# A change to a kernel

A Trainium2 kernel in Tile. Each change is traced through the code before it is run; then its result is given, and at the end why.

## The inputs

From the reference program:

~~~python
D_MODEL = 1024
BATCH = 1
SEQ = 256
DEPTH = 2
GRID_W = 64
CTX_LEN = 256
N_MIXERS = 2
N_A_LAYERS = (DEPTH + N_MIXERS - 1) // N_MIXERS
N_B_LAYERS = DEPTH // N_MIXERS
NORM_EPS = 1e-6
N_MOD = 6
CONV_W = 4
CONV_PAD = (2, 1)
LRU_WIDTH = D_MODEL
LRU_HEADS = 4
LRU_BLOCK = LRU_WIDTH // LRU_HEADS
LRU_C = 8.0
DN_QK_HEADS = 8
DN_V_HEADS = 16
DN_HEAD_K = 128
DN_HEAD_V = 128
DN_KEY_DIM = DN_QK_HEADS * DN_HEAD_K
DN_VAL_DIM = DN_V_HEADS * DN_HEAD_V
DN_CONV_DIM = 2 * DN_KEY_DIM + DN_VAL_DIM
DN_IN_DIM = DN_CONV_DIM + DN_VAL_DIM + 4 * DN_V_HEADS
DN_CHUNK = 64
D_FF = -(-8 * D_MODEL // (3 * 256)) * 256
kernel_name = 'hybrid_rglru_gdn_prefix_ctx_dit'
_drawn_inputs = setup_inputs
def setup_inputs(seed: int = 0) -> dict:
    key = jax.random.key(seed)
    ks = jax.random.split(key, 26)
    f32 = jnp.float32
    D = D_MODEL
    def nrm(k, shape, scale):
        return scale * jax.random.normal(k, shape, f32)
    lam_u = jax.random.uniform(ks[12], (N_A_LAYERS, 2, LRU_WIDTH), f32, 0.9, 0.999)
    lam_a = lam_u ** (1.0 / LRU_C)
    dt = jnp.exp(jax.random.uniform(ks[17], (N_B_LAYERS, 2, DN_V_HEADS), f32, math.log(1e-3), math.log(1e-1)))
    return {
        'x': nrm(ks[0], (BATCH, SEQ, D), 1.0),
        'c': nrm(ks[1], (BATCH, D), 1.0),
        'ctx': nrm(ks[2], (BATCH, CTX_LEN, D), 1.0),
        'c_ctx': nrm(ks[3], (D,), 1.0),
        'ada_w': nrm(ks[4], (DEPTH, D, N_MOD * D), D ** -0.5),
        'ada_b': nrm(ks[5], (DEPTH, N_MOD * D), 0.01),
        'norm_g': 1.0 + nrm(ks[6], (DEPTH, 2, D), 0.02),
        'final_norm_g': 1.0 + nrm(ks[7], (D,), 0.02),
        'rg_w_in': nrm(ks[8], (N_A_LAYERS, D, 2 * LRU_WIDTH), D ** -0.5),
        'rg_b_in': nrm(ks[9], (N_A_LAYERS, 2 * LRU_WIDTH), 0.01),
        'rg_conv_w': nrm(ks[10], (N_A_LAYERS, CONV_W, LRU_WIDTH), CONV_W ** -0.5),
        'rg_conv_b': nrm(ks[11], (N_A_LAYERS, LRU_WIDTH), 0.01),
        'rg_gate_w': nrm(ks[13], (N_A_LAYERS, 2, 2, LRU_HEADS, LRU_BLOCK, LRU_BLOCK), LRU_BLOCK ** -0.5),
        'rg_gate_b': nrm(ks[14], (N_A_LAYERS, 2, 2, LRU_WIDTH), 0.01),
        'rg_lambda': jnp.log(lam_a) - jnp.log1p(-lam_a),
        'rg_w_out': nrm(ks[15], (N_A_LAYERS, LRU_WIDTH, D), LRU_WIDTH ** -0.5),
        'rg_b_out': nrm(ks[16], (N_A_LAYERS, D), 0.01),
        'dn_w_in': nrm(ks[18], (N_B_LAYERS, D, DN_IN_DIM), D ** -0.5),
        'dn_conv_w': nrm(ks[19], (N_B_LAYERS, CONV_W, DN_CONV_DIM), CONV_W ** -0.5),
        'dn_a_log': jnp.log(jax.random.uniform(ks[20], (N_B_LAYERS, 2, DN_V_HEADS), f32, 1.0, 16.0)),
        'dn_dt_bias': dt + jnp.log(-jnp.expm1(-dt)),
        'dn_norm_w': 1.0 + nrm(ks[21], (N_B_LAYERS, DN_HEAD_V), 0.02),
        'dn_w_out': nrm(ks[22], (N_B_LAYERS, DN_VAL_DIM, D), DN_VAL_DIM ** -0.5),
        'ffn_w_gu': nrm(ks[23], (DEPTH, D, 2 * D_FF), D ** -0.5),
        'ffn_w_down': nrm(ks[24], (DEPTH, D_FF, D), D_FF ** -0.5),
    }
def setup_inputs(seed=0):
    import zlib
    import numpy as np
    out = dict(_drawn_inputs(seed))
    spreads = {}
    factors = {'norm_g': 2.731,
     'final_norm_g': 8.211,
     'rg_gate_b': 8.0,
     'rg_b_out': 40.124,
     'dn_norm_w': 26.935}
    for name, (base, spread) in spreads.items():
        noise = np.random.default_rng([zlib.crc32(name.encode()), seed]).standard_normal(out[name].shape)
        drawn = base * np.exp(spread * noise) if base else spread * noise
        out[name] = __import__('jax').numpy.asarray(drawn.astype(out[name].dtype))
    for name, factor in factors.items():
        out[name] = (out[name] * factor).astype(out[name].dtype)
    return out
~~~

## The kernel

This version passes the check below. Parts that the changes do not touch are left out, as marked.

~~~python
from contextlib import ExitStack
from itertools import count
import heapq
import numpy as np
import concourse.bass as bass
import concourse.tile as tile
from concourse import mybir
from concourse._compat import with_exitstack
F32 = mybir.dt.float32
F32R = mybir.dt.float32r
AF = mybir.ActivationFunctionType
OP = mybir.AluOpType
PSUM = bass.MemoryType.PSUM
DRAM = bass.MemoryType.DRAM
D = 1024
NK = 8
EPS = 1e-6
FF = 22
NQK = 8
NV = 16
_SM = {}
_o = 0
# ... lines 23 to 26 left out
SM_COLS = _o
NB = {"raw": 3, "whi": 2, "wlo": 2, "t2k": 6}
# ... lines 29 to 54 left out
TUNE = dict(ev=2000, a=0, e=0, n=0, l=0, p=0, c=0, z=10000, stay=(100, 0), lo=0, g0=4, g1=5)
# ... lines 56 to 72 left out
    def ap(self):
        return _AP(self, (), self.sh)
class _AP:
    def __init__(self, tile_, ops, sh):
        self.t, self.ops, self.sh = tile_, ops, sh
        self.dt = tile_.dtype
    @property
    def shape(self):
        return self.sh.shape
    def _with(self, op, sh):
        r = _AP(self.t, self.ops + (op,), sh)
        r.dt = self.dt
        return r
    def __getitem__(self, idx):
        idx = idx if isinstance(idx, tuple) else (idx,)
        sidx = idx
        if not self.t.dram and isinstance(idx[0], slice) and idx[0] != slice(None):
            a, b = idx[0].start or 0, 128 if idx[0].stop is None else idx[0].stop
            sidx = (slice(a // 32, -(-b // 32)),) + idx[1:]
        return self._with(("get", idx), self.sh[sidx])
    def rearrange(self, pattern, **sizes):
        return self._with(("rearrange", pattern, sizes), _shuffle(self.sh, pattern, sizes))
    def to_broadcast(self, shape):
        lead = self.sh.shape[0]
        return self._with(("bcast", list(shape)), np.broadcast_to(self.sh, [lead] + list(shape[1:])))
    def bitcast(self, dt):
        r = self._with(("bitcast", dt), self.sh)
        r.dt = dt
        return r
    def raw(self, offset, ap):
        return self._with(("raw", offset, ap), self.sh)
    def blocks(self):
        m = np.zeros(self.t.nblk, dtype=bool)
        m[(self.sh // self.t.unit).ravel()] = True
        return np.flatnonzero(m)
# ... lines 108 to 121 left out
    def free(self):
        return int(np.prod(self.sh.shape[1:]))
class _Op:
    __slots__ = ("alts", "args", "kw", "tiles", "deps", "prio", "idx", "bytes", "succ", "ndep", "ready", "fin", "rows")
_TABLE = {"Tanh": 7, "Exp": 1, "Gelu_apprx_tanh": 2, "Silu": 4, "Sqrt": 8}
_TABLE_SETS = (1, 2, 4, 8)
class _Pool:
    count = 0
    def __init__(self, rec, guard, psum=False, dram=False, bufs=1):
        _Pool.count += 1
        self.uid, self.rec, self.guard, self.psum, self.dram, self.bufs = _Pool.count, rec, guard, psum, dram, bufs
        self.pool = guard.__enter__()
    def tile(self, shape, dtype, tag=None, bufs=None, name=None):
        return _Tile(self, shape, dtype, tag, bufs or self.bufs, name, self.dram).ap()
    def close(self):
        self.rec.flush()
        self.guard.__exit__(None, None, None)
class _Engine:
    def __init__(self, rec, name, real):
        self._rec, self._name, self._real = rec, name, real
    def __getattr__(self, method):
        fn = getattr(self._real, method)
        return lambda *a, **k: self._rec.add(self._name, method, fn, a, k)
_PLAN = None
class Recorder:
    DMA_RATE = 360.0
    DMA_LATENCY = 2000
    TICK, TICK_COLUMNS = 10240 / 3, 3060
    LATENCY = {"PE": {"PE": 0, "DVE": 196, "ACT": 197, "POOL": 224, "SP": 200},
# ... lines 151 to 154 left out
    def __init__(self, tc, nc):
        self.tc, self.nc = tc, nc
        self.ops, self.bias = [], 0
        self.base = 0
        self.T, self.V, self.S = (_Engine(self, n, e) for n, e in
                                  (("PE", nc.tensor), ("DVE", nc.vector), ("ACT", nc.scalar)))
        self.G, self.sync = _Engine(self, "POOL", nc.gpsimd), _Engine(self, "SP", nc.sync)
        self.log = []
    def _any(self, *alts):
        eng = {"ACT": self.S, "DVE": self.V, "POOL": self.G}
        self.add_any([(e, m, getattr(eng[e]._real, m), a, k) for e, m, a, k in alts])
    def copy(self, out, in_):
        self._any(("ACT", "activation", (out, in_, AF.Copy), {}), ("DVE", "tensor_copy", (out, in_), {}))
    def scaled(self, out, in_, scale):
        self._any(("ACT", "activation", (out, in_, AF.Copy), {"scale": scale}),
                  ("DVE", "tensor_scalar", (out, in_, scale, None, OP.mult), {}))
    def affine(self, out, in_, scale, bias):
        self._any(("ACT", "activation", (out, in_, AF.Identity), {"scale": scale, "bias": bias}),
                  ("DVE", "tensor_scalar", (out, in_, scale, bias, OP.mult, OP.add), {}))
    def plus(self, out, in_, bias):
        self._any(("ACT", "activation", (out, in_, AF.Identity), {"bias": bias}),
                  ("DVE", "tensor_scalar", (out, in_, bias, None, OP.add), {}))
    def tt(self, out, a, b, op):
        self._any(("DVE", "tensor_tensor", (out, a, b, op), {}), ("POOL", "tensor_tensor", (out, a, b, op), {}))
    @staticmethod
    def mark(ap):
        return np.unique(ap.t.writer[ap.blocks()]).tolist()
    def pool(self, psum=False, dram=False, bufs=1, **kw):
        if psum:
            kw["space"] = PSUM
        if dram:
            kw["space"] = DRAM
        return _Pool(self, self.tc.tile_pool(bufs=bufs, **kw), psum, dram, bufs)
# ... lines 188 to 228 left out
    def add(self, eng, method, fn, a, k):
        self.add_any([(eng, method, fn, a, k)])
    def add_any(self, alts):
        _, method, _, a, k = alts[0]
        after = k.pop("after", ())
# ... lines 234 to 285 left out
    def flush(self):
# ... lines 287 to 322 left out
        def offer(op):
            t0 = op.ready
            for t in op.tiles:
                if t.at is None:
                    waiting.setdefault(t, []).append(op)
                    return
                t0 = max(t0, t.at)
            for e in op.alts:
                heapq.heappush(fut[e], (t0, op.prio, op.idx))
        def grant(key, now):
            q = fifo.get(key)
            while q and free[key] > 0:
                t = q.pop(0)
                free[key] -= 1
                t.at = now
                for op in waiting.pop(t, []):
                    offer(op)
# ... lines 340 to 347 left out
        while done < len(ops):
# ... lines 349 to 385 left out
            def bank_free(op, e):
                return max((f + self.LATENCY[x][e] for t in op.tiles if t.psum for x, f in t.used.items() if x != e),
                           default=0.0)
            wait = bank_free(op, e)
            if len(op.alts) > 1:
                other = min((max(clock[x], bt, bank_free(op, x)) + op.alts[x][0], x) for x in op.alts if x != e)
                if other[0] < max(clock[e], wait) + cost and not (avail[other[1]] and avail[other[1]][0] < (p, i)):
                    heapq.heappush(fut[e], (max(other[0] - cost, bt + 50), p, i))
                    continue
# ... lines 395 to 397 left out
            if e == "PE":
# ... lines 399 to 405 left out
                columns += work
            if e == "ACT" and tab and not tab & table:
                others = [(p2, i2) for p2, i2 in avail[e] if p2 < p + 400 and ops[i2 - base].fin is None
                          and len(ops[i2 - base].alts) == 1
                          and (not ops[i2 - base].alts[e][1] or ops[i2 - base].alts[e][1] & table)]
                if others:
                    x = min(others)
# ... lines 413 to 416 left out
                    cost, tab = op.alts[e][:2]
                if tab and not tab & table:
                    table = next(s for s in _TABLE_SETS if tab & s)
                    cost += 1283
# ... lines 421 to 429 left out
            order.append((e, op))
            if _PLAN is not None:
                _PLAN.append((len(self.log), e, clock[e] - cost, cost, op))
            done += 1
            for s in op.succ:
                lat = max(self.LATENCY[e][x] for x in s.alts)
                s.ready = max(s.ready, fin + (0 if op.bytes else lat))
                s.ndep -= 1
                if not s.ndep:
                    offer(s)
            for t in op.tiles:
                t.left -= 1
                t.last = max(t.last, fin)
                if not t.left and not t.dram:
                    free[t.key] += 1
                    grant(t.key, t.last + (220 if t.psum else 130))
        self.log.append((max(clock.values()), dict(clock)))
        real = lambda x: x.real() if isinstance(x, _AP) else x
        for e, op in order:
            for x in list(op.args) + list(op.kw.values()):
                if isinstance(x, _AP) and x.t.real is None:
                    t = x.t
                    t.real = t.pool.pool.tile(t.shape, t.dtype, tag=t.tag, bufs=t.bufs, name=t.name)
# ... lines 453 to 460 left out
def hybrid_block(ctx: ExitStack, tc: tile.TileContext, I, out, dbg=None):
    nc = tc.nc
    ctx.enter_context(tc.manual_schedule())
    R = Recorder(tc, nc)
    T, V, S, G, sync = R.T, R.V, R.S, R.G, R.sync
    dbg = dbg or {}
    def dump(name, ap):
        if name in dbg:
            sync.dma_start(out=dbg[name], in_=ap)
    cp = R.pool(name="consts")
    wp = R.pool(name="weights")
    hp = R.pool(name="hpool")
    tp = R.pool(name="temps")
    ps_pool = R.pool(name="psum", psum=True)
    cur = {"small": tp, "bg": [], "turn": 0, "wide": True, "hold": (), "late": (), "quota": 1000}
    banks = {"mm": 2, "ta": 1, "tr": 2, "st": 3}
    def bank(tag, name="ps"):
        if tag == "mm" and cur["wide"]:
            tag = ("mm", "tr", "st", "mm", "st", "tr", "st")[cur["turn"] % 7]
            cur["turn"] += 1
        return ps_pool.tile([128, 512], F32, tag=tag, bufs=banks[tag], name=name)
    def tmp(cols=512, dt=F32, name="tmp", tag="t2k", bufs=NB["t2k"]):
        t = tp.tile([128, 512], dt, tag=tag, bufs=bufs, name=name)
        return t[:, :cols] if cols != 512 else t
    def small(shape, name, tag=None, bufs=2):
        return cur["small"].tile(shape, F32, tag=tag or name, bufs=bufs, name=name)
    sm = cp.tile([128, SM_COLS], F32, name="sm")
    sync.dma_start(out=sm, in_=I["small"])
    def P(name):
        o, w = _SM[name]
        return sm[:, o:o + w]
    xp = R.pool(name="xpool")
    x = xp.tile([128, NK, 512], F32, name="x", tag="gn", bufs=2)
    sync.dma_start(out=x[:, :, 0:256], in_=I["ctxT"])
    sync.dma_start(out=x[:, :, 256:512], in_=I["xT"])
    dr = R.pool(name="dr", dram=True)
    x2d = dr.tile([128, NK, 256], F32, name="x2d")
    ident = cp.tile([128, 128], F32, name="ident")
    G.memset(ident, 0.0)
    G.affine_select(out=ident, in_=ident, pattern=[[-1, 128]], compare_op=OP.not_equal, fill=1.0, base=0,
                    channel_multiplier=1)
    ones = cp.tile([128, 128], F32, name="ones")
    G.memset(ones, 1.0)
    ncol = cp.tile([128, 1], F32, name="ncol")
    G.memset(ncol, 1.0 / (32 * D))
    nhalf = cp.tile([128, 16], F32, name="nhalf")
    G.memset(nhalf, -0.5)
    cs = cp.tile([128, NK, 32], F32, name="cs")
    G.memset(cs, 0.0)
    S.activation(cs[:, :, 0:2], P("c").rearrange("p (v k) -> p k v", v=2), AF.Silu)
    def raw_load(src, cols=1024):
        r = wp.tile([128, 1024], F32, tag="raw", bufs=NB["raw"], name="raw")
        sync.dma_start(out=r[:, :cols], in_=src, after=cur["hold"])
        return r
    def weight(src, cols=1024):
        r = raw_load(src, cols)
        hi = wp.tile([128, 1024], F32R, tag="whi", bufs=NB["whi"], name="whi")
        lo = wp.tile([128, 1024], F32R, tag="wlo", bufs=NB["wlo"], name="wlo")
        R.copy(hi[:, :cols], r[:, :cols])
        (R.tt if cur["wide"] or TUNE["lo"] else G.tensor_tensor)(lo[:, :cols], r[:, :cols], hi[:, :cols].bitcast(F32),
                                                                 OP.subtract)
        return hi, lo
    early = []
    def ahead(*srcs):
        early.extend(weight(src) for src in srcs)
    def mm3(ps, wh, wl, xh, xl, start, stop):
        T.matmul(ps, wh, xh, start=start, stop=False)
        T.matmul(ps, wh, xl, start=False, stop=False)
        T.matmul(ps, wl, xh, start=False, stop=stop)
    def split(src, hi, lo):
        R.copy(hi, src)
        R.tt(lo, src, hi.bitcast(F32), OP.subtract)
    mods = {}
    def ada_steps(l, m):
        if l not in mods:
            mods[l] = cp.tile([128, 6, NK, 2], F32, name=f"mod{l}")
        ps = bank("ta", "ps_ada")
        for k in range(NK):
            r = next(cur["araw"])
            sync.dma_start(out=r, in_=I["ada_w"][l, m, k], after=cur["late"])
            for g in range(4):
                T.matmul(ps[32 * g:32 * g + 32, 0:256], cs[:, k, :], r[:, 256 * g:256 * g + 256],
                         start=(k == 0), stop=(k == NK - 1))
            if k < NK - 1:
                yield
        ev = tmp(256, name="ada_ev")
        S.activation(ev, ps[:, 0:256], AF.Copy)
        pt = bank("ta", "ps_adat")
        for t in range(2):
            T.transpose(pt[:, 128 * t:128 * t + 128], ev[:, 128 * t:128 * t + 128], ident)
        b = P("ada_b")[:, (l * 6 + m) * 8:(l * 6 + m) * 8 + 8]
        V.tensor_tensor(mods[l][:, m].rearrange("p (g t) v -> p g t v", t=2),
                        pt[:, 0:256].rearrange("p (t g c) -> p g t c", t=2, g=4)[:, :, :, 0:2],
                        b.rearrange("p (g t o) -> p g t o", t=2, o=1).to_broadcast([128, 4, 2, 2]), OP.add)
        yield
    def ada(l, m):
        for _ in ada_steps(l, m):
            pass
    def ada_later(l, *ms):
        cur["bg"] += [ada_steps(l, m) for m in ms]
    def bg_step(n=1):
        cur["quota"] -= n
        while n and cur["bg"] and cur["quota"] >= 0:
            if next(cur["bg"][0], "end") == "end":
                cur["bg"].pop(0)
            else:
                n -= 1
    def bg_drain():
        cur["quota"] = 1000
        while cur["bg"]:
            bg_step()
    def gain(l, which, m):
        a = cp.tile([128, NK, 2], F32, name=f"gain{l}{which}")
        o = (l * 2 + which) * 8
        V.scalar_tensor_tensor(a, mods[l][:, m], 1.0,
                               P("norm_g")[:, o:o + 8].rearrange("p (k o) -> p k o", o=1).to_broadcast([128, NK, 2]),
                               OP.add, OP.mult)
        return a
    def rstd(xs, n):
        ps = bank("mm", "ps_ss")
        for k in range(NK):
            sq = tmp(n, name="sq")
            c0 = 0
            for ap in xs(k):
                w = ap.shape[-1]
                S.activation(sq[:, c0:c0 + w], ap, AF.Square)
                c0 += w
            g = k % 4
            T.matmul(ps[32 * g:32 * g + 32, 0:n], ones[:, 0:32], sq, start=(k < 4), stop=(k >= 4))
        s1 = tmp(n, name="s1")
        S.activation(s1, ps[:, 0:n], AF.Copy)
        nb = n // 128
        p2 = bank("mm", "ps_ms")
        for c in range(nb):
            T.matmul(p2[:, c:c + 1], s1[:, 128 * c:128 * c + 128], ncol, start=True, stop=True)
        ms = small([128, 4], "ms")
        V.tensor_scalar(ms[:, 0:nb], p2[:, 0:nb], EPS, None, OP.add)
        rs = small([128, 4], "rs")
        G.tensor_tensor(rs[:, 0:nb], ms[:, 0:nb], nhalf[:, 0:nb], OP.pow)
        dg = tmp(n, name="dg")
        V.tensor_tensor(dg.rearrange("p (c i) -> p c i", i=128),
                        ident.rearrange("p (o i) -> p o i", o=1).to_broadcast([128, nb, 128]),
                        rs[:, 0:nb].rearrange("p (c o) -> p c o", o=1).to_broadcast([128, nb, 128]), OP.mult)
        p3 = bank("mm", "ps_rs")
        T.matmul(p3[:, 0:n], ones, dg, start=True, stop=True)
        return p3
    def lift(k, c, xg, bias, hh, hl):
        R.plus(hh[:, k, c], xg, bias)
        if k % 2:
            h = tmp(xg.shape[-1], name="h")
            R.plus(h, xg, bias)
            R.tt(hl[:, k, c], h, hh[:, k, c].bitcast(F32), OP.subtract)
        else:
            V.scalar_tensor_tensor(hl[:, k, c], xg, bias, hh[:, k, c].bitcast(F32), OP.add, OP.subtract)
    def normed(xs, n, r, gn, shift, hh, hl):
        for k in range(NK):
            xg = tmp(n, name="xg")
            c0 = 0
            for ap, v in xs(k):
                c = slice(c0, c0 + ap.shape[-1])
                V.scalar_tensor_tensor(xg[:, c], ap, gn[:, k, v:v + 1], r[:, c], OP.mult, OP.mult)
                lift(k, c, xg[:, c], shift[:, k, v:v + 1], hh, hl)
                c0 = c.stop
    def both(t):
        return lambda k: [(t[:, k, 0:256], 1), (t[:, k, 256:512], 0)]
    m0 = R.pool(name="mix0")
    ring = xp.tile([128, 4, 1024], F32, name="ring", tag="gn", bufs=2)
    ring2 = m0.tile([128, 4, 1024], F32, name="ring2", tag="ol", bufs=1)
    chunks = [(ring, ring2)[i // 4 % 2][:, i % 4, :] for i in range(16)]
    cur["araw"] = iter(chunks)
    r0 = rstd(lambda k: [x[:, k, :]], 512)
    xns = []
    xall = m0.tile([128, NK, 512], F32, name="xall", tag="oh", bufs=1)
    for k in range(NK):
        xn = xall[:, k, :]
        V.tensor_tensor(xn, x[:, k, :], r0, OP.mult)
        xns.append(xn)
    ada(0, 1)
    ada(0, 0)
    g01 = gain(0, 0, 1)
    cur["hold"] = R.mark(chunks[11])
    cur["araw"] = (ring[:, i % 4, :] for i in count())
    for k in range(NK):
        for v, c in ((1, slice(0, 256)), (0, slice(256, 512))):
            R.scaled(xns[k][:, c], xns[k][:, c], g01[:, k, v:v + 1])
    def softplus(z, n, new):
        e, d, q = new(n), new(n), new(n)
        S.activation(e, z, AF.Abs)
        S.activation(e, e, AF.Exp, scale=-1.0)
        V.tensor_scalar(d, e, 2.0, None, OP.add)
        V.reciprocal(d, d)
# ... lines 652 to 663 left out
    sp2 = cp.tile([128, 16], F32, name="sp2")
    V.tensor_scalar(sp2, spl, 2.0, None, OP.mult)
    spm4 = cp.tile([128, 16], F32, name="spm4")
    V.tensor_scalar(spm4, spl, -4.0, None, OP.mult)
    gbh = cp.tile([128, 32], F32, name="gbh")
    V.tensor_scalar(gbh, P("gate_b"), 0.5, None, OP.mult)
    hh = hp.tile([128, NK, 512], F32R, name="hh", tag="hh")
    hl = hp.tile([128, NK, 512], F32R, name="hl", tag="hl")
    for k in range(NK):
        for v, c in ((1, slice(0, 256)), (0, slice(256, 512))):
            lift(k, c, xns[k][:, c], mods[0][:, 0, k, v:v + 1], hh, hl)
    cur["late"] = R.mark(hh)
    oh = m0.tile([128, NK, 512], F32R, name="oh", tag="oh", bufs=1)
    ol = m0.tile([128, NK, 512], F32R, name="ol", tag="ol", bufs=1)
    def product(src, n_k, xs, n, wmap=lambda w, k: w[:, 128 * k:128 * k + 128]):
        wh, wl = early.pop(0) if early else weight(src)
        bg_step()
        ps = bank("mm", "ps_mm")
        for k in range(n_k):
            a, b = xs(k)
            mm3(ps[:, 0:n], wmap(wh, k), wmap(wl, k), a, b, k == 0, k == n_k - 1)
        return ps
    hx = lambda k: (hh[:, k, :], hl[:, k, :])
    U = {}
    def rg_u(h):
        for j in range(2):
            t = 2 * h + j
            ps = product(I["rg_w_in"][t], NK, hx, 512)
            up = m0.tile([128, 2, 259], F32, tag="upad", bufs=2, name="up")
            G.memset(up[:, :, 0:2], 0.0)
            G.memset(up[:, :, 258:259], 0.0)
            S.activation(up[:, :, 2:258], ps.rearrange("p (s t) -> p s t", s=2), AF.Identity,
                         bias=P("b_in")[:, t:t + 1])
            u = m0.tile([128, 512], F32, tag="u", bufs=4, name="u")
            u3 = u.rearrange("p (s t) -> p s t", s=2)
            cw = P("conv_w")
            V.tensor_scalar(u3, up[:, :, 0:256], cw[:, t:t + 1], P("conv_b")[:, t:t + 1], OP.mult, OP.add)
            for i in range(1, 4):
                V.scalar_tensor_tensor(u3, up[:, :, i:i + 256], cw[:, 8 * i + t:8 * i + t + 1], u3, OP.mult, OP.add)
            uh = m0.tile([128, 512], F32R, tag="uh", bufs=4, name="uh")
            ul = m0.tile([128, 512], F32R, tag="ul", bufs=4, name="ul")
            split(u, uh, ul)
            U[t] = (u, uh, ul)
    Y = {}
    def rg_y(h):
        for j in range(2):
            t = 2 * h + j
            ps = product(I["rg_w_in"][8 + t], NK, hx, 512)
            y = m0.tile([128, 512], F32, tag="y", bufs=3, name="y")
            S.activation(y, ps, AF.Gelu_apprx_tanh, bias=P("b_in")[:, 8 + t:9 + t])
            Y[t] = y
    H = {}
    def rg_gates(h):
        parts = []
        for d in range(2):
            wh, wl = weight(I["rg_gate_w"][h, d])
            bg_step()
            for j in range(2):
                t = 2 * h + j
                pg = []
                for g in range(2):
                    ps = bank("mm", "ps_g")
                    for k in range(2):
                        o = (g * 2 + k) * 256 + 128 * j
                        _, uh, ul = U[2 * h + k]
                        mm3(ps, wh[:, o:o + 128], wl[:, o:o + 128], uh, ul, k == 0, k == 1)
                    pg.append(ps)
                i = d * 8 + t
                tr = tmp(name="tr")
                S.activation(tr, pg[0], AF.Tanh, scale=0.5, bias=gbh[:, (d * 2) * 8 + t:(d * 2) * 8 + t + 1])
                iu = m0.tile([128, 512], F32, tag="iu", bufs=4, name="iu")
                S.activation(iu, pg[1], AF.Tanh, scale=0.5, bias=gbh[:, (d * 2 + 1) * 8 + t:(d * 2 + 1) * 8 + t + 1])
                V.scalar_tensor_tensor(iu, iu, 1.0, U[t][0], OP.add, OP.mult)
                th = tmp(name="th")
                S.activation(th, tr, AF.Tanh, scale=sp2[:, i:i + 1], bias=sp2[:, i:i + 1])
                S.activation(tr, tr, AF.Exp, scale=spm4[:, i:i + 1], bias=spm4[:, i:i + 1])
                V.scalar_tensor_tensor(th, tr, 1.0, th, OP.add, OP.mult)
                a = m0.tile([128, 512], F32, tag="a", bufs=4, name="a")
                R.affine(a, th, -1.0, 1.0)
                nv = m0.tile([128, 512], F32, tag="nv", bufs=4, name="nv")
                V.scalar_tensor_tensor(nv, th, 2.0, th, OP.subtract, OP.mult)
                parts.append((d, t, a, nv, iu))
        hs = {}
        for d, t, a, nv, iu in parts:
            S.activation(nv, nv, AF.Sqrt, scale=-0.25)
        for d, t, a, nv, iu in parts:
            R.tt(iu, nv, iu, OP.mult)
            s = nv
            if d == 0:
                V.tensor_tensor_scan(s, a, iu, 0.0, OP.mult, OP.add)
            else:
                V.tensor_tensor_scan(s[:, 255::-1], a[:, 255::-1], iu[:, 255::-1], 0.0, OP.mult, OP.add)
                V.tensor_tensor_scan(s[:, 511:255:-1], a[:, 511:255:-1], iu[:, 511:255:-1], s[:, 0:1],
                                     OP.mult, OP.add)
            hs[d, t] = s
        for j in range(2):
            t = 2 * h + j
            H[t] = (hs[0, t], hs[1, t])
    def rg_out(h):
        for j in range(2):
            t = 2 * h + j
            f, b = H[t]
            R.tt(f, f, b, OP.add)
            R.tt(f, f, Y[t], OP.mult)
            split(f, oh[:, t, :], ol[:, t, :])
    ada_later(0, 2, 3, 4)
    rg_u(0)
    rg_u(1)
    rg_gates(0)
    rg_y(0)
    rg_out(0)
    rg_u(2)
    rg_gates(1)
    rg_y(1)
    rg_out(1)
# ... lines 779 to 786 left out
    gb = cp.tile([128, NK, 2], F32, name="gb")
    V.tensor_tensor(gb, mods[0][:, 2], P("b_out").rearrange("p (k o) -> p k o", o=1).to_broadcast([128, NK, 2]),
                    OP.mult)
    for t in range(NK):
        ps = product(I["rg_w_out"][t], NK, lambda k: (oh[:, k, :], ol[:, k, :]), 512)
        y = tmp(name="yo")
        for v, c0 in ((1, 0), (0, 256)):
            R.affine(y[:, c0:c0 + 256], ps[:, c0:c0 + 256], mods[0][:, 2, t, v:v + 1], gb[:, t, v:v + 1])
        R.tt(x[:, t, :], x[:, t, :], y, OP.add)
    r1 = rstd(lambda k: [x[:, k, :]], 512)
    ahead(I["ffn_gu"][0, 0, 0], I["ffn_gu"][0, 1, 0])
    ada_later(0, 5)
    bg_step(TUNE["g0"])
    m0.close()
    def ffn(l, xs, n, r, upd, hh, hl, gn):
        normed(xs, n, r, gn, mods[l][:, 3], hh, hl)
        fp = R.pool(name=f"ffn{l}")
        if l == 0:
            ring = fp.tile([128, 2, 1024], F32, name="ring")
            cur["araw"] = ((ring, spare)[i // 2 % 2][:, i % 2, :] for i in count())
        fh = fp.tile([128, FF, n], F32R, name="fh")
        fl = fp.tile([128, FF, n], F32R, name="fl")
        for j in range(FF):
            xk = lambda k: (hh[:, k, 0:n], hl[:, k, 0:n])
            pg = product(I["ffn_gu"][l, 0, j], NK, xk, n)
            pu = product(I["ffn_gu"][l, 1, j], NK, xk, n)
            sg = tmp(n, name="sg")
            S.activation(sg, pg[:, 0:n], AF.Silu)
            V.tensor_tensor(sg, sg, pu[:, 0:n], OP.mult)
            split(sg, fh[:, j, :], fl[:, j, :])
        for t in range(NK):
            ps = bank("mm", "ps_dn")
            for c0 in range(0, FF, 8):
                w = min(8, FF - c0)
                wh, wl = weight(I["ffn_down"][l, t, :, 128 * c0:128 * (c0 + w)], 128 * w)
                bg_step()
                for k in range(w):
                    mm3(ps[:, 0:n], wh[:, 128 * k:128 * k + 128], wl[:, 128 * k:128 * k + 128],
                        fh[:, c0 + k, :], fl[:, c0 + k, :], c0 + k == 0, c0 + k == FF - 1)
            upd(t, ps)
        return fp
    dump("x1", x.rearrange("p k t -> p (k t)"))
    g02 = gain(0, 1, 4)
    ada_later(1, 0, 1, 2, 3, 4)
    cur["quota"] = 48 - TUNE["g0"] - TUNE["g1"]
    x2 = xp.tile([128, 2 * NK, 256], F32, name="x2", tag="gn", bufs=2)
    x2, spare = x2[:, 0:NK, :], x2[:, NK:, :].rearrange("p (a b) t -> p a (b t)", a=2)
    def upd0(t, ps):
        V.scalar_tensor_tensor(x[:, t, 0:256], ps[:, 0:256], mods[0][:, 5, t, 1:2], x[:, t, 0:256], OP.mult, OP.add)
        V.scalar_tensor_tensor(x2[:, t, :].rearrange("p (w r) -> p r w", r=4),
                               ps[:, 256:512].rearrange("p (r w) -> p r w", r=4), mods[0][:, 5, t, 0:1],
                               x[:, t, 256:512].rearrange("p (r w) -> p r w", r=4), OP.mult, OP.add)
# ... lines 839 to 847 left out
    fp.close()
    cur["wide"] = False
    hh = hp.tile([128, NK, 512], F32R, name="hh", tag="hh")
    hl = hp.tile([128, NK, 512], F32R, name="hl", tag="hl")
    normed(xs1, 512, r2, g11, mods[1][:, 0], hh, hl)
    dn = R.pool(name="dnet")
    cur["small"] = dn
    hx1 = lambda k: (hh[:, k, :], hl[:, k, :])
    hxl = lambda k: (hh[:, k, 256:512], hl[:, k, 256:512])
    scratch = xp.tile([128, 32, 128], F32, tag="gn", bufs=2, name="scratch")
    pieces = iter(range(32))
    def piece(n):
        return scratch[:, next(pieces), 0:n]
    phalf = dn.tile([128, 4], F32, name="phalf")
    G.memset(phalf, 0.5)
    def tri(sign):
        t = piece(128)
        G.memset(t, 1.0)
        G.affine_select(out=t, in_=t, pattern=[[sign, 128]], compare_op=OP.is_ge, fill=0.0, base=0,
                        channel_multiplier=-sign)
        return t
    ut = [tri(1), tri(-1)]
    ps = product(I["dn_w_in"][48], NK, hx1, 512)
    baT = tmp(name="baT")
    S.activation(baT[0:64, :], ps[0:64, :], AF.Copy)
    pt = bank("tr", "ps_ba")
    for c in range(4):
        T.transpose(pt[:, 64 * c:64 * c + 64], baT[0:64, 128 * c:128 * c + 128], ident[0:64, 0:64])
# ... lines 876 to 878 left out
    beta = dn.tile([128, 4, 32], F32, name="beta")
    S.activation(beta, ba[:, :, 0, :], AF.Tanh, scale=0.5)
    V.tensor_scalar(beta, beta, 0.5, 0.5, OP.mult, OP.add)
    za = piece(128).rearrange("p (c h) -> p c h", c=4)
# ... lines 883 to 888 left out
    V.scalar_tensor_tensor(ga, sp.rearrange("p (c h) -> p c h", c=4), -1.0, bc(ea), OP.mult, OP.mult)
    ps = bank("tr", "ps_gc")
    g4 = ga.rearrange("p c (d h) -> p c d h", d=2)
    for d in range(2):
        T.matmul(ps[:, 64 * d:64 * d + 64], ut[d], g4[:, :, d, :], start=True, stop=True)
    T.matmul(ps[:, 128:256], ones, ga.rearrange("p c h -> p (c h)"), start=True, stop=True)
    gc = dn.tile([128, 4, 2, 16], F32, name="gc")
    V.tensor_copy(gc, ps[:, 0:128].rearrange("p (d c h) -> p c d h", d=2, c=4))
    ngc = dn.tile([128, 4, 2, 16], F32, name="ngc")
    V.tensor_scalar(ngc, gc, -1.0, None, OP.mult)
    egl = dn.tile([128, 4, 2, 16], F32, name="egl")
    eglc = dn.tile([128, 4, 2, 16], F32, name="eglc")
# ... lines 901 to 904 left out
    negc = dn.tile([128, 4, 2, 16], F32, name="negc")
    S.activation(negc, gc, AF.Exp)
    V.tensor_scalar(negc, negc, -1.0, None, OP.mult)
    rows = dr.tile([128, 128], F32, name="rows")
    pt = bank("tr", "ps_gt")
    T.transpose(pt[:, 0:128], gc.rearrange("p c d h -> p (c d h)"), ident)
    gr = tmp(128, name="gr")
    S.activation(gr, pt[:, 0:128], AF.Copy)
    sync.dma_start(out=rows, in_=gr)
    spill = dr.tile([NQK, 128, 2, 256], F32, name="spill")
    kspill = dr.tile([NQK, 128, 512], F32, name="kspill")
    vspill = dr.tile([NQK, 2, 128, 512], F32, name="vspill")
    def conv_silu(ps, tile_i, ns, dst=None):
# ... lines 918 to 921 left out
        R.bias -= TUNE["ev"]
        R.scaled(u, ps[:, 0:256 * ns], cw[:, 64 + tile_i:65 + tile_i])
        for i in (0, 1, 3):
            o, n = slice(max(0, 2 - i), min(256, 258 - i)), slice(max(0, i - 2), min(256, 254 + i))
# ... lines 926 to 930 left out
    A = {}
    GT = {}
    def stage_a(h):
        a = A[h] = {}
        ps = product(I["dn_w_in"][8 + h], NK, hx1, 512)
        kT = a["kT"] = dn.tile([128, 512], F32, tag="kT", bufs=8, name="kT")
# ... lines 937 to 940 left out
        k = dn.tile([128, 4, 128], F32, tag="kv", bufs=2, name="k")
        R.copy(k, pt.rearrange("p (c d) -> p c d", c=4))
        ssk = small([128, 4], "ssk")
        junk = dn.tile([128, 256], F32, tag="sqq", bufs=1, name="junk")[:, 0:128]
# ... lines 945 to 952 left out
        for j in range(2):
            ps = product(I["dn_w_in"][16 + 2 * h + j], NK, hx1, 512)
            v2 = conv_silu(ps, 16 + 2 * h + j, 2)
            vp = dn.tile([128, 4, 128], F32, tag="kv", bufs=2, name="vp")
# ... lines 957 to 962 left out
        ps = product(I["dn_w_in"][h], NK, hxl, 256)
        qT = a["qT"] = dn.tile([128, 256], F32, tag="qT", bufs=5, name="qT")
        conv_silu(ps, h, 1, qT)
        sq = dn.tile([128, 256], F32, tag="sqq", bufs=1, name="sqq")
        S.activation(sq, qT, AF.Square)
        ps = bank("ta", "ps_ssq")
# ... lines 969 to 972 left out
    def sidx(c, d, hv):
        return (c * 2 + d) * 4 + hv
    def stage_e(g):
        t = GT[g] = {}
        gn = t["gn"] = xp.tile([128, 32, 128], F32, tag="gn", bufs=2, name="gn")
# ... lines 978 to 991 left out
    def stage_n(g):
# ... lines 993 to 1024 left out
        w = dn.tile([128, 32, 32], F32, tag="lane", bufs=3, name="lw")
# ... lines 1026 to 1029 left out
        m = dn.tile([128, 256], F32, tag="xo", bufs=1, name="lmul")
# ... lines 1031 to 1036 left out
        dd = dn.tile([128, 32, 32], F32, tag="lane", bufs=3, name="ld")
        dt = dn.tile([128, 32, 32], F32, tag="lane", bufs=3, name="ldt")
# ... lines 1039 to 1041 left out
    def stage_l(g, dd, dt):
        gn = GT[g]["gn"]
        xo = dn.tile([128, 16, 64], F32, tag="xo", bufs=1, name="xo")
# ... lines 1045 to 1049 left out
        B = [slice(32 * b, 32 * b + 32) for b in range(4)]
        LO, HI = slice(0, 64), slice(64, 128)
        w1 = dn.tile([128, 32, 32], F32, tag="lane", bufs=3, name="lw1")
# ... lines 1053 to 1093 left out
        def first(d, half):
            if half == 0:
                w2s[d] = dn.tile([128, 16, 64], F32, tag="lane", bufs=3, name="lw2")
            ps = bank("tr", "ps_w2")
            for i in range(8):
                c, hv = 2 * half + i // 4, i % 4
                s = sidx(c, d, hv)
                rhs = xo[LO, 4 * c + hv, :] if d == 0 else gn[LO, s, 0:64]
                T.matmul(ps[HI, 64 * i:64 * i + 64], gn[LO, s, 64:128], rhs, start=True, stop=True)
            w24 = w2s[d].rearrange("p (c h) i -> p c h i", h=4)
            R.copy(w24[HI, 2 * half:2 * half + 2], ps[HI, :].rearrange("p (c h i) -> p c h i", c=2, h=4))
# ... lines 1105 to 1123 left out
    def stage_p(g):
# ... lines 1125 to 1127 left out
        for q in range(2):
            hv = 4 * g + 2 * q
            qg = dn.tile([128, 2, 2, 2, 128], F32, tag="qg", bufs=2, name="qg")
            at = dn.tile([128, 2, 2, 2, 128], F32, tag="at", bufs=2, name="at")
# ... lines 1132 to 1166 left out
    ORDER = ((0, 1, 2, 3), (1, 0, 3, 2))
    def stage_c(g):
# ... lines 1169 to 1173 left out
        for q in range(2):
            kk[q] = dn.tile([128, 4, 128], F32, tag="kl", bufs=2, name="kl")
            sync.dma_start(out=kk[q].rearrange("p c d -> p (c d)"), in_=kspill[2 * g + q])
            vv[q] = dn.tile([128, 2, 4, 128], F32, tag="vl", bufs=2, name="vl")
            for j in range(2):
                sync.dma_start(out=vv[q][:, j].rearrange("p c e -> p (c e)"), in_=vspill[2 * g + q, j])
        for i in range(4):
            cs2 = [ORDER[d][i] for d in range(2)]
            pk, py, po, pS, r, y, vb, kw = {}, {}, {}, {}, {}, {}, {}, {}
            for q in range(2):
                hs = slice(2 * q, 2 * q + 2)
                kT = A[2 * g + q]["kT"]
                vb[q] = dn.tile([128, 2, 128], F32, tag="vb", bufs=2, name="vb")
                R.tt(vb[q], vv[q][:, :, cs2[1]], col(bt[:, cs2[1], 1, hs]), OP.mult)
                if i < 3:
                    kw[q] = dn.tile([128, 2, 2, 128], F32, tag="kw", bufs=2, name="kw")
# ... lines 1190 to 1197 left out
            for q in range(2):
                if i:
                    r[q] = dn.tile([128, 2, 2, 128], F32, tag="r", bufs=2, name="r")
# ... lines 1201 to 1211 left out
            for q in range(2):
                y[q] = dn.tile([128, 2, 2, 128], F32, tag="yy", bufs=2, name="yy")
                R.copy(y[q], four(py[q]))
                if i < 3:
                    pS[q] = bank("st", "ps_s")
                    for d in range(2):
                        for j in range(2):
                            T.matmul(four(pS[q])[:, d, j], kw[q][:, d, j], y[q][:, d, j], start=True, stop=True)
            for q in range(2):
                if i >= 2:
                    po[q] = bank("st", "ps_o")
                    for d in range(2):
                        for j in range(2):
                            p = four(po[q])[:, d, j]
                            T.matmul(p, qg[q][:, cs2[d] - 2, d, j], S0[q][:, d, j], start=True, stop=False)
                            T.matmul(p, at[q][:, cs2[d] - 2, d, j], y[q][:, d, j], start=False, stop=True)
                    if i == 2:
                        oa[q] = dn.tile([128, 2, 2, 128], F32, tag="oa", bufs=2, name="oa")
# ... lines 1230 to 1234 left out
                if i == 0:
                    S0[q] = dn.tile([128, 2, 2, 128], F32, tag="S", bufs=2, name="S")
                    R.copy(S0[q], four(pS[q]))
                elif i < 3:
                    hs = slice(4 * g + 2 * q, 4 * g + 2 * q + 2)
                    for d in range(2):
                        R.tt(S0[q][:, d], S0[q][:, d], col(egl[:, cs2[d], d, hs]), OP.mult)
                    V.tensor_tensor(S0[q], four(pS[q]), S0[q], OP.add)
        for q in range(2):
# ... lines 1244 to 1247 left out
            junk = dn.tile([128, 2, 128], F32, tag="vb", bufs=2, name="junk")[:, 0]
# ... lines 1249 to 1255 left out
            if h == 0:
                dump("o_h0", o4)
            pt = bank("st", "ps_ot")
            for c in range(2):
                for j in range(2):
                    T.transpose(pt[:, 256 * j + 128 * c:256 * j + 128 * c + 128], o[:, c, j, :], ident)
            on = dn.tile([128, 512], F32, tag="kw", bufs=2, name="on")
            R.scaled(on, pt, P("dnorm_w"))
            if "on" in dbg:
                sync.dma_start(out=dbg["on"][h], in_=on)
# ... lines 1266 to 1269 left out
    def at(stage, key, *a):
        R.bias = TUNE[key]
        r = stage(*a)
        R.bias = 0
        return r
# ... lines 1275 to 1277 left out
    X = {0: at(stage_n, "n", 0)}
    at(stage_a, "a", 2)
    at(stage_a, "a", 3)
    def gate(h, on):
        zs = ZS[h].rearrange("p j t -> p (j t)")
        V.tensor_tensor(zs, zs, on, OP.mult)
        split(zs, GO["h"][:, 2 * h:2 * h + 2, :].rearrange("p j t -> p (j t)"),
              GO["l"][:, 2 * h:2 * h + 2, :].rearrange("p j t -> p (j t)"))
    ZS, GO = {}, {}
    for g in range(4):
        if g == 3:
            R.bias = TUNE["z"]
            for t in range(NV):
                ps = product(I["dn_w_in"][32 + t], NK, hxl, 256)
                if t % 2 == 0:
                    zs = ZS[t // 2] = dn.tile([128, 2, 256], F32, tag="kT", bufs=8, name="zs")
                S.activation(zs[:, t % 2], ps[:, 0:256], AF.Silu)
            GO["h"] = hp.tile([128, NV, 256], F32R, name="oh1", tag="hh")
            GO["l"] = hp.tile([128, NV, 256], F32R, name="ol1", tag="hl")
# ... lines 1297 to 1314 left out
    dn.close()
    cur["small"] = tp
    cur["wide"] = True
    x2 = xp.tile([128, 2 * NK, 256], F32, name="x2b", tag="gn", bufs=2)[:, 0:NK, :]
    sync.dma_start(out=x2, in_=x2d)
    for t in range(NK):
        ps = bank("mm", "ps_wo")
        for half in range(2):
            wh, wl = early.pop(0) if early else weight(I["dn_w_out"][t, :, 1024 * half:1024 * half + 1024])
# ... lines 1324 to 1327 left out
        V.scalar_tensor_tensor(x2[:, t, :], ps[:, 0:256], mods[1][:, 2, t, 0:1], x2[:, t, :], OP.mult, OP.add)
    dump("x3", x2)
    h2h = hp.tile([128, NK, 256], F32R, name="h2h", tag="hh")
    h2l = hp.tile([128, NK, 256], F32R, name="h2l", tag="hl")
    def upd1(t, ps):
        V.scalar_tensor_tensor(x2[:, t, :], ps[:, 0:256], mods[1][:, 5, t, 0:1], x2[:, t, :], OP.mult, OP.add)
    r3 = rstd(lambda k: [x2[:, k, :]], 256)
    cur["late"] = R.mark(x2[:, 4, :])
    ring = xp.tile([128, 4, 1024], F32, name="ring1", tag="gn", bufs=2)
    cur["araw"] = (ring[:, i % 4, :] for i in count())
    ada(1, 5)
    fp = ffn(1, lambda k: [(x2[:, k, :], 0)], 256, r3, upd1, h2h, h2l, g12)
    r = rstd(lambda k: [x2[:, k, :]], 256)
    for k in range(NK):
        o = tmp(256, name="fin")
        V.scalar_tensor_tensor(o, x2[:, k, :], P("fin_g")[:, k:k + 1], r[:, 0:256], OP.mult, OP.mult)
        sync.dma_start(out=out[:, k, :], in_=o)
    for p in (fp, dr, xp, ps_pool, tp, hp, wp, cp):
        p.close()
def _layout(inp):
    g = lambda n: np.asarray(inp[n])
    A = np.ascontiguousarray
# ... lines 1350 to 1356 left out
    def act(v):
        return A(v.T.reshape(NK, 128, -1).transpose(1, 0, 2))
    def wt(w):
        k, n = w.shape
        return A(w.reshape(k // 128, 128, n // 128, 128).transpose(2, 1, 0, 3).reshape(n // 128, 128, k))
# ... lines 1362 to 1375 left out
def kernel(**inputs):
    import concourse.bacc as bacc
    from concourse.bass_utils import run_bass_kernel_spmd
    nc = bacc.Bacc("TRN2", target_bir_lowering=False, num_devices=1)
    arrays = _layout(inputs)
    ins = {n: nc.dram_tensor(n, v.shape, mybir.dt.from_np(v.dtype), kind="ExternalInput").ap()
           for n, v in arrays.items()}
    out = nc.dram_tensor("out", (128, NK, 256), F32, kind="ExternalOutput").ap()
    with tile.TileContext(nc) as tc:
        hybrid_block(tc, ins, out)
    r = run_bass_kernel_spmd(nc, [arrays], core_ids=[0]).results[0]["out"]
    return np.ascontiguousarray(r.reshape(128, NK, 64, 4).transpose(3, 2, 1, 0).reshape(1, 256, D))
~~~

## The check

Each version is built for the chip and then run in the instruction-level simulator with its race detector on. The run must end, and the outputs must be finite and agree with the reference within bounds. A version can fail by a data race, a semaphore race, a deadlock, NaN or inf, wrong values, a read of memory that it has not written, or a refusal by the build. The simulator fills memory that was never written with NaN and refuses most reads of bytes that still belong to an earlier tile. Tile gives a tile its slot at its first write; tiles of one tag take their slots in the order in which the code first writes them, while other ready work may be reordered; a deadlock over slots is found when the kernel is built. The race detector takes semaphore waits and drains, with what follows from them, as order. Queue order serves between TensorE's matmuls and transposes, except in the row-tile case below; on another engine it does not order a compute instruction's write after an earlier compute instruction's read, whatever the distance. It also counts as data races, when nothing orders them, two engines on one PSUM bank and 32-partition quadrant, reads included; two matmuls from different row tiles of one tiling mode into one bank and quadrant; and two Pool instructions in which different Q7 cores both read or both write the same 16 partitions, the cores being counted from each operand's start partition. A wait on an engine's compute instruction covers its earlier compute instructions. Most reads of SBUF or PSUM bytes last written under another tensor's name are refused, padding included.

## Change 1, to the kernel above

~~~diff
--- before.py
+++ after.py
@@ -508,6 +508,10 @@
     cs = cp.tile([128, NK, 32], F32, name="cs")
     G.memset(cs, 0.0)
     S.activation(cs[:, :, 0:2], P("c").rearrange("p (v k) -> p k v", v=2), AF.Silu)
+    sel = cp.tile([128, 2, 32], F32, name="sel")
+    G.memset(sel, 0.0)
+    for v in range(2):
+        G.memset(sel[:, v, v:v + 1], 1.0)
     def raw_load(src, cols=1024):
         r = wp.tile([128, 1024], F32, tag="raw", bufs=NB["raw"], name="raw")
         sync.dma_start(out=r[:, :cols], in_=src, after=cur["hold"])
@@ -531,18 +535,35 @@
         R.copy(hi, src)
         R.tt(lo, src, hi.bitcast(F32), OP.subtract)
     mods = {}
-    def ada_steps(l, m):
+    def ada_steps(l, m, direct=False):
         if l not in mods:
             mods[l] = cp.tile([128, 6, NK, 2], F32, name=f"mod{l}")
-        ps = bank("ta", "ps_ada")
+        if direct:
+            ps = bank("ta", "ps_ada")
         for k in range(NK):
             r = next(cur["araw"])
             sync.dma_start(out=r, in_=I["ada_w"][l, m, k], after=cur["late"])
-            for g in range(4):
-                T.matmul(ps[32 * g:32 * g + 32, 0:256], cs[:, k, :], r[:, 256 * g:256 * g + 256],
-                         start=(k == 0), stop=(k == NK - 1))
+            if direct:
+                for g in range(4):
+                    T.matmul(ps[32 * g:32 * g + 32, 0:256], cs[:, k, :], r[:, 256 * g:256 * g + 256],
+                             start=(k == 0), stop=(k == NK - 1))
+            else:
+                acc = cur["acc"]
+                if k == 0:
+                    for v in range(2):
+                        R.scaled(acc[:, v], r, cs[:, k, v:v + 1])
+                else:
+                    V.scalar_tensor_tensor(acc[:, 0], r, cs[:, k, 0:1], acc[:, 0], OP.mult, OP.add)
+                    S.activation(r, r, AF.Copy, scale=cs[:, k, 1:2])
+                    R.tt(acc[:, 1], acc[:, 1], r, OP.add)
             if k < NK - 1:
                 yield
+        if not direct:
+            ps = bank("ta", "ps_ada")
+            for v in range(2):
+                for g in range(4):
+                    T.matmul(ps[32 * g:32 * g + 32, 0:256], sel[:, v, :], acc[:, v, 256 * g:256 * g + 256],
+                             start=(v == 0), stop=(v == 1))
         ev = tmp(256, name="ada_ev")
         S.activation(ev, ps[:, 0:256], AF.Copy)
         pt = bank("ta", "ps_adat")
@@ -554,7 +575,7 @@
                         b.rearrange("p (g t o) -> p g t o", t=2, o=1).to_broadcast([128, 4, 2, 2]), OP.add)
         yield
     def ada(l, m):
-        for _ in ada_steps(l, m):
+        for _ in ada_steps(l, m, direct=True):
             pass
     def ada_later(l, *ms):
         cur["bg"] += [ada_steps(l, m) for m in ms]
@@ -639,7 +660,7 @@
     ada(0, 0)
     g01 = gain(0, 0, 1)
     cur["hold"] = R.mark(chunks[11])
-    cur["araw"] = (ring[:, i % 4, :] for i in count())
+    cur["araw"], cur["acc"] = (ring[:, i % 2, :] for i in count()), ring[:, 2:4, :]
     for k in range(NK):
         for v, c in ((1, slice(0, 256)), (0, slice(256, 512))):
             R.scaled(xns[k][:, c], xns[k][:, c], g01[:, k, v:v + 1])
@@ -803,7 +824,7 @@
         fp = R.pool(name=f"ffn{l}")
         if l == 0:
             ring = fp.tile([128, 2, 1024], F32, name="ring")
-            cur["araw"] = ((ring, spare)[i // 2 % 2][:, i % 2, :] for i in count())
+            cur["araw"], cur["acc"] = (ring[:, i % 2, :] for i in count()), spare
         fh = fp.tile([128, FF, n], F32R, name="fh")
         fl = fp.tile([128, FF, n], F32R, name="fl")
         for j in range(FF):
@@ -1334,8 +1355,9 @@
     r3 = rstd(lambda k: [x2[:, k, :]], 256)
     cur["late"] = R.mark(x2[:, 4, :])
     ring = xp.tile([128, 4, 1024], F32, name="ring1", tag="gn", bufs=2)
-    cur["araw"] = (ring[:, i % 4, :] for i in count())
-    ada(1, 5)
+    cur["araw"], cur["acc"] = (ring[:, i % 2, :] for i in count()), ring[:, 2:4, :]
+    for _ in ada_steps(1, 5):
+        pass
     fp = ffn(1, lambda k: [(x2[:, k, :], 0)], 256, r3, upd1, h2h, h2l, g12)
     r = rstd(lambda k: [x2[:, k, :]], 256)
     for k in range(NK):
~~~

### Trace

1. The diff, hunk by hunk.
- Hunk 1: new `sel` [128, 2, 32] F32 in `cp`, three `G.memset` on Pool.
- Hunk 2: `ada_steps` gains `direct`. The non-direct path accumulates into `cur["acc"]` [128, 2, 1024] on ACT, DVE or Pool, scales `r` in place, then runs 8 matmuls with `sel` into a "ta" PSUM tile. `acc = cur["acc"]` is read inside the `k` loop.
- Hunk 3: `ada` passes `direct=True`.
- Hunk 4: in mix0, `araw` cycles `ring[:, 0:2]` and `acc` is `ring[:, 2:4, :]` (tag "gn").
- Hunk 5: in `ffn` with `l == 0`, `araw` cycles the `fp` ring and `acc` becomes `spare`, the upper half of `x2`.
- Hunk 6: `ring1` is split the same way, and (1, 5) runs non-direct.

2. Are the `sel` writes legal and ordered? Each memset spans all 128 partitions from partition 0, so every Q7 core writes its own 16 partitions in all three instructions, and no cross-core pair arises. Growth is 256 bytes per partition. `sel` is fully written before the first matmul reads it.

3. Is the arithmetic equal to the old form? Old: `ps[32g+c, n]` = sum over k, p of `cs[p,k,c]*r_k[p,256g+n]`. New: `acc[p,v,:]` = sum over k of `cs[p,k,v]*r_k[p,:]`. `sel[:, v, :]` has ones in column v only, so row v of each quadrant gets the partition sum of `acc[:, v]` and the other rows get 0. The results match, provided one generator keeps one `acc` from k=0 to k=7.

4. PSUM flags. `start=(v == 0)` on four outputs at partitions 0, 32, 64, 96. The Trainium skill, PSUM — Partial Sum Buffer, states that a first matmul clears bits only on the quadrants it writes. So the g=1 start leaves g=0 alone, and the v=1 matmuls add. All operands start at SBUF partition 0 with K=128, one row tile. Tag "ta" has one slot: `ps` is read by the `ev` copy before `pt` is written, and both now fall within one step.

5. Operands. `R.scaled(acc[:, v], r, cs[:, k, v:v+1])` uses a [128, 1] F32 pointer scalar on ACT or DVE. `V.scalar_tensor_tensor` has all inputs at partition 0. `R.tt` on Pool touches SBUF only. In each trip after k=0 DVE reads `r`, then `S.activation(r, r, ...)` overwrites it. Tile tracks that write-after-read on the tile, and the issue order comes from `add_any`, whose dependency lines are left out.

6. How many `next` calls does a generator take? Seven yields for k=0..6, then k=7 plus the epilogue and the final `yield`: 8 counted steps. A ninth call returns "end", pops, and is not counted in `n`.

7. Mix0 background. `ada_later(0, 2, 3, 4)` queues 24 steps. Each head group gives 2 (`rg_u`) + 2 (`rg_gates`) + 2 (`rg_y`) = 6 steps, so 4 groups give 24; lines 779 to 786 are left out. `gb` reads `mods[0][:, 2]` afterwards, and the 8 `rg_w_out` products call `bg_step` again, so these three generators finish with `acc = ring[:, 2:4, :]`. Sharing the area in turn is sound, since k=0 overwrites it after the previous `sel` matmuls read it.

8. Does a generator straddle the change of `cur["acc"]`? The lines are `ada_later(0, 5)` then `bg_step(TUNE["g0"])` with `g0=4`. The queue holds only (0, 5), and quota is still ample for the 4 steps.
- Step 1: k=0, `R.scaled` writes `ring[:, 2]` and `ring[:, 3]`.
- Steps 2 to 4: k=1, 2, 3 accumulate there. The generator stops at the yield after k=3.
- `m0.close()` flushes. `ada_later(1, 0, 1, 2, 3, 4)` queues behind (0, 5). The quota 48 - 4 - 5 = 39 agrees: 6 generators of 8 steps make 48, of which 4 are done.

9. The resumption. `x2 = xp.tile([128, 2 * NK, 256], ..., tag="gn", bufs=2)` is a new tile. `x` holds one "gn" slot and `ring` held the other, both 16 KiB per partition, so `x2` takes the slot of `ring`. `spare` is `x2[:, 8:16, :]` viewed as [128, 2, 1024], bytes 8192 to 16383. In `ffn(0)`, `cur["acc"]` becomes `spare`. The first `product` (j=0) calls `bg_step()`, which resumes (0, 5) at k=4 and executes `acc = cur["acc"]` again. As k is not 0, it issues `V.scalar_tensor_tensor(acc[:, 0], r, cs[:, 4, 0:1], acc[:, 0], OP.mult, OP.add)`, which reads `spare[:, 0]`.

10. Who wrote `spare` under the name `x2` before that read? `upd0` writes only `x2[:, t, :]` for t below 8, and later. The DMA into `spare` existed in the old `araw` and goes with hunk 5. The k=0 `R.scaled` of (1, 0) comes after (0, 5) finishes. No printed line writes it; lines 839 to 847, which hold the `ffn` call, are left out.

11. What do the bytes hold? `ring[:, 2:4, :]` is also bytes 8192 to 16383 of that slot, so the partial sums of k=0..3 lie physically at the same address and the numbers could even come out right. They were last written under the name `ring`, and the check refuses most reads of bytes that still belong to an earlier tile. The instruction is read-modify-write, so its read precedes any write under `x2`. `R.tt(acc[:, 1], acc[:, 1], r, OP.add)` has the same fault on `spare[:, 1]`.

12. Could the build stop earlier? `ring` has its last accessor at k=3, inside the flush of `m0.close()`, so it is released and `x2` gets its slot: no slot cycle. The accessing instruction also writes `x2`, so the tile has a first write. Whether the builder refuses a read of an unwritten region of a tile, the Trainium skill does not say.

13. Remaining places. Generators (1, 0) to (1, 4) start on `spare` with k=0; 39 steps end at (1, 4) k=2, and the rest runs in the left-out lines 839 to 847, with no printed change of `cur["acc"]` there. In hunk 6, (1, 5) runs whole on `ring1`, k=0 writing before k=1 reads. `x2b` and `ring1` fill the two "gn" slots, and `mods[1][:, 5]` is written before `upd1` reads it. The two-deep `araw` reuse orders each DMA after the readers two trips back through the same tile tracking.

14. Weighing. Steps 2 to 7 close. The fault of steps 8 to 11 is fixed by program order and holds on every schedule: generator (0, 5) resumes at k=4 on `spare`, never written under `x2`. The forecast is a refusal of that read in the simulator, ahead of any NaN or wrong value in `mods[0][:, 5]`.

Verdict before the run: it reads memory that it has not written, or goes out of bounds (chance of passing: 5 in 100).

### Result

The version read memory that it had not written, or went out of bounds.

~~~text
RuntimeError: Attempt to read data for sbuf tensor x2_2149 (id: 319) accessed memory that's potentially conflicting with
  - ring_89 (line 452, id: 10)
~~~

## Trying a fix

Steps 8 to 11 found it. `ring_89` is `ring`, whose slot `x2_2149` took; `acc` moved to `spare` with generator (0, 5) only four of eight steps done. Its accumulation can be made to end on `ring`; raising `g0` to 8 does so, whereas carrying sums across would need both tiles.

~~~diff
--- before.py
+++ after.py
@@ -53,5 +53,5 @@
     a = sh.reshape([dims[x] for x in full]).transpose([full.index(x) for g in rhs for x in g])
     return a.reshape([int(np.prod([dims[x] for x in g])) for g in rhs])
-TUNE = dict(ev=2000, a=0, e=0, n=0, l=0, p=0, c=0, z=10000, stay=(100, 0), lo=0, g0=4, g1=5)
+TUNE = dict(ev=2000, a=0, e=0, n=0, l=0, p=0, c=0, z=10000, stay=(100, 0), lo=0, g0=8, g1=5)
 class _Tile:
     def __init__(self, pool, shape, dtype, tag, bufs, name, dram):
~~~

Eight steps carry (0, 5) through its `mods[0][:, 5]` write before `m0.close()`. The quota becomes 48 - 8 - 5 = 35, so the feed-forward phase still ends at (1, 4) k=2, and (1, 0) k=0 writes `spare` before any read. No space is added. The risk is a second fault in the left-out lines 839 to 847 or in the later accumulation, which the first one hid; the printed counts make that unlikely. Chance of passing: 86 in 100.

The patched version passed the check.

The pass confirms that the refused read is gone; the patched version was not run on a chip. The patch cures the fault: (0, 5) ends on `ring` before `m0.close()`. It gives up spreading four background steps over the products of `ffn`. It still rests on `g0` being at least 8; `bg_drain()` in place of `bg_step(TUNE["g0"])`, with the quota's `g0` at 8, would also finish (0, 5) there, but was not run. Lines 839 to 847 passed unseen.

## Why change 1 failed

The rule comes from the check and the message: most reads of bytes last written under another tensor's name are refused, this one included. In the kernel before the change, the sum of a generator stayed in its PSUM tile across the yields, and `spare` was read only after a DMA wrote it under `x2`.

`ring[:, 2:4, :]` and `spare` cover the same bytes of the slot, so the partial sums likely survive on a chip. No run settles this.

The trace in hindsight. Steps 8 to 11 hold and decided it. The message settles step 10's doubt that the left-out lines 839 to 847 might write `spare` first, and step 12's doubt that the build might refuse earlier. Steps 5, 7 and 13 rested on left-out lines (`add_any`, 779 to 786, 839 to 847). The failing run stopped at the fault; the patched version ran to the end and passed with those lines in it. Its 35 steps in place of 39 reach the same point as in step 13, (1, 4) k=2.

To carry over. When a generator that is stepped in the background carries a running sum in a buffer looked up from shared state such as `cur["acc"]`, count its steps up to each reassignment. Check that every resumed trip reads bytes that were last written under the name of the tile through which it reads them.
